# A change to a kernel

A Trainium2 kernel in raw Bass. Each change is traced through the code before it is run; then its result is given, and at the end why.

## The inputs

From the reference program:

~~~python
D_MODEL = 2048
BATCH = 1
SEQ = 256
DEPTH = 1
N_META = 16
RWKV_HEAD = 64
RWKV_HEADS = D_MODEL // RWKV_HEAD
RWKV_DIM = RWKV_HEADS * RWKV_HEAD
DECAY_LORA = 96
ICL_LORA = 96
GATE_LORA = 256
DECAY_SCALE = math.exp(-0.5)
GN_EPS = 64e-5
POOL_WINDOWS = (2, 4, 8, 16)
POOL_GROUPS = len(POOL_WINDOWS)
POOL_DIM = D_MODEL // 2
POOL_GROUP_DIM = POOL_DIM // POOL_GROUPS
N_BRANCHES = 2
RWKV_SPLITS = (RWKV_DIM, RWKV_DIM, RWKV_DIM, DECAY_LORA, ICL_LORA, GATE_LORA)
RWKV_COLS = sum(RWKV_SPLITS)
IN_COLS = RWKV_COLS + POOL_DIM + N_BRANCHES * D_MODEL
PEER_HEADS = 8
PEER_TOPK = 16
N_KEYS = 128
N_EXPERTS = N_KEYS * N_KEYS
PEER_KEY_DIM = 256
PEER_HALF = PEER_KEY_DIM // 2
PEER_BLOCK = 128
DN_ALPHA = (2.0 * DEPTH) ** 0.25
DN_BETA = (8.0 * DEPTH) ** -0.25
LN_EPS = 1e-5
kernel_name = 'hybrid_rwkv7_pool_peer_deepnorm'
_drawn_inputs = setup_inputs
def setup_inputs(seed: int = 0) -> dict:
    key = jax.random.key(seed)
    ks = iter(jax.random.split(key, 40))
    nrm = lambda shape, scale: jax.random.normal(next(ks), shape, jnp.float32) * scale
    uni = lambda shape, lo, hi: jax.random.uniform(next(ks), shape, jnp.float32, lo, hi)
    L, D = DEPTH, D_MODEL
    return {
        'x': nrm((BATCH, SEQ, D), 1.0),
        'meta_tokens': nrm((N_META, D), 1.0),
        'ln_in_g': 1.0 + nrm((D,), 0.05),
        'ln_in_b': nrm((D,), 0.05),
        'w_in': nrm((L, D, IN_COLS), D ** -0.5),
        'mu_shift': uni((L, RWKV_COLS), 0.0, 1.0),
        'w0': uni((L, RWKV_DIM), -4.0, 2.0),
        'w_w2': nrm((L, DECAY_LORA, RWKV_DIM), DECAY_LORA ** -0.5),
        'a0': nrm((L, RWKV_DIM), 0.5),
        'w_a2': nrm((L, ICL_LORA, RWKV_DIM), ICL_LORA ** -0.5),
        'w_g2': nrm((L, GATE_LORA, RWKV_DIM), GATE_LORA ** -0.5),
        'k_k': 0.85 + nrm((L, RWKV_DIM), 0.05),
        'k_a': 1.0 + nrm((L, RWKV_DIM), 0.05),
        'r_k': nrm((L, RWKV_HEADS, RWKV_HEAD), 0.1),
        'gn_g': 1.0 + nrm((L, RWKV_DIM), 0.05),
        'gn_b': nrm((L, RWKV_DIM), 0.05),
        'w_pool': nrm((L, POOL_GROUPS, POOL_GROUP_DIM, POOL_GROUP_DIM), POOL_GROUP_DIM ** -0.5),
        'pool_scale': 1.0 + nrm((L, POOL_DIM), 0.1),
        'b_gate': nrm((L, N_BRANCHES, D), 0.1),
        'w_branch_a': nrm((L, RWKV_DIM, D), RWKV_DIM ** -0.5),
        'w_branch_b': nrm((L, POOL_DIM, D), POOL_DIM ** -0.5),
        'w_out': nrm((L, D, D), DN_BETA * D ** -0.5),
        'ln1_g': 1.0 + nrm((L, D), 0.05),
        'ln1_b': nrm((L, D), 0.05),
        'w_q_peer': nrm((L, D, PEER_HEADS * PEER_KEY_DIM), D ** -0.5),
        'sub_keys': nrm((L, 2, N_KEYS, PEER_HALF), PEER_HALF ** -0.5),
        'u_table': nrm((L, N_EXPERTS, D), D ** -0.5),
        'v_table': nrm((L, N_EXPERTS, D), DN_BETA),
        'ln2_g': 1.0 + nrm((L, D), 0.05),
        'ln2_b': nrm((L, D), 0.05),
    }
def setup_inputs(seed=0):
    import zlib
    import numpy as np
    out = dict(_drawn_inputs(seed))
    spreads = {}
    factors = {}
    for name, (base, spread) in spreads.items():
        noise = np.random.default_rng([zlib.crc32(name.encode()), seed]).standard_normal(out[name].shape)
        drawn = base * np.exp(spread * noise) if base else spread * noise
        out[name] = __import__('jax').numpy.asarray(drawn.astype(out[name].dtype))
    for name, factor in factors.items():
        out[name] = (out[name] * factor).astype(out[name].dtype)
    return out
~~~

## The kernel

This version passes the check below. Parts that the changes do not touch are left out, as marked.

~~~python
import concourse.bass as bass
from concourse import mybir
from contextlib import ExitStack
import numpy as np
F32 = mybir.dt.float32
I32 = mybir.dt.int32
U32 = mybir.dt.uint32
F32R = mybir.dt.float32r
ALU = mybir.AluOpType
ACT = mybir.ActivationFunctionType
AX = mybir.AxisListType
P = 128
D = 2048
KT = D // P
META = 16
SEQ = 256
T = META + SEQ
TT = SEQ // P
HEAD = 64
PAIRS = D // P
CH = 64
NCH = 5
TP = NCH * CH
# ... lines 24 to 34 left out
HEADS = 8
TOPK = 16
N_KEYS = 128
ALPHA = 2.0 ** 0.25
LEVELS = 6
C_ID, C_ONES, C_SCAN, C_SU, C_IU, C_M1, C_IST = 0, 128, 256, 576, 640, 704, 768
# ... lines 41 to 62 left out
class Core:
    def __init__(self, nc, ctx):
        self.nc, self.ctx, self.sems = nc, ctx, []
    def sem(self, name):
        s = self.nc.alloc_semaphore(name)
        self.sems.append(s)
        return s
    def release_sems(self):
# ... lines 71 to 78 stand in the diff
    if not isinstance(value, int) or value > 0:
        eng.wait_ge(sem, value)
def leading_bits(nc, high, x):
    return nc.vector.tensor_copy(high.bitcast(F32R), x)
def rest_bits(eng, low, x, high):
    return eng.tensor_tensor(low.bitcast(F32R), x, high, ALU.subtract)
def split(nc, high, low, x):
    leading_bits(nc, high, x)
    nc.vector.drain()
# ... lines 88 to 91 left out
        mm = nc.tensor.matmul(out, a.bitcast(F32R), b.bitcast(F32R), start=start and n == 0, stop=stop and n == 2)
    return mm
def input_stage(k, w):
    nc = k.nc
    with ExitStack() as ctx:
        xm = k.sb("x_meta", [META, D], ctx=ctx)
        gam = k.sb("ln_in_gamma", [P, D], ctx=ctx)
        bet = k.sb("ln_in_beta", [P, D], ctx=ctx)
        raw = k.sb("raw_vectors", [P, 2, P], ctx=ctx)
        stats = k.sb("ln_stats", [P, 3, 4, 6], ctx=ctx)
        mv = k.sb("ln_mean_var", [P, 3, 2], ctx=ctx)
        rs = k.sb("ln_rstd", [P, 3, 2], ctx=ctx)
        tp = [k.ps(f"turn{i}", [P, 512], ctx) for i in range(4)]
        pv = k.ps("turn_vectors", [P, 256], ctx)
        s_zero, s_rest = k.sem("in_zero"), k.sem("in_rest")
        s_x0, s_const, s_x, s_raw = k.sem("in_x0"), k.sem("in_const"), k.sem("in_x"), k.sem("in_raw")
        s_gb, s_var, s_rstd, s_h = k.sem("in_gamma_beta"), k.sem("in_var"), k.sem("in_rstd"), k.sem("in_h")
        s_turn, s_out, s_pv = k.sem("in_turned"), k.sem("in_evacuated"), k.sem("in_vectors_turned")
        ident = k.const[:, C_ID:C_ID + P]
        tiles = [(xm[:, :], META, 0), (k.h[:, 0, :], P, META), (k.h[:, 1, :], P, META + P)]
        block = ctx.enter_context(nc.Block())
        @block.sync
        def _(sp):
            sp.dma_start(k.h[:, 0, :], w["x"][0, 0:P, :]).then_inc(s_x0, 16)
            sp.dma_start(k.h[:, 1, :], w["x"][0, P:SEQ, :]).then_inc(s_x, 16)
            sp.dma_start(xm[:], w["meta_tokens"]).then_inc(s_x, 16)
            sp.dma_start(gam[:], w["ln_in_g"].rearrange("(a d) -> a d", a=1).to_broadcast((P, D))).then_inc(s_gb, 16)
            sp.dma_start(bet[:], w["ln_in_b"].rearrange("(a d) -> a d", a=1).to_broadcast((P, D))).then_inc(s_gb, 16)
            sp.dma_start(k.const[:], w["consts"]).then_inc(s_const, 16)
            src = w["w_in"][0].rearrange("(k p) c -> p k c", p=P)
            for g in range(4):
                sp.dma_start(k.lora_raw[:, 4 * g:4 * g + 4, :], src[:, 4 * g:4 * g + 4, LORA0:POOL0]).then_inc(k.s_lora_w[g], 16)
        @block.gpsimd
        def _(pool):
# ... lines 126 to 129 left out
            rows = [mu] + [w[n][0].rearrange("(r c) -> r c", c=P) for n in ("w0", "a0", "k_k", "k_a")]
# ... lines 131 to 216 left out
        wh, wt = (k.sb(f"lora_weights{n}", [P, KT, POOL0 - LORA0], ctx=ctx) for n in ("_high", "_rest"))
        pp = [k.ps(f"lora_project{i}", [P, T], ctx) for i in range(len(k.lora_tiles))]
        s_w, s_split = k.s_lora_w, k.sem("lora_split")
        s_mm, s_own, s_mix = k.sem("lora_projected"), k.sem("lora_own"), k.sem("lora_mixed")
        block = ctx.enter_context(nc.Block())
        @block.tensor
        def _(pe):
            for g in range(4):
                pe.wait_ge(s_split, g + 1)
                for i, (c0, n) in enumerate(k.lora_tiles):
                    for kt in range(4 * g, 4 * g + 4):
                        mm = product(nc, pp[i][0:n, :], [x[:, kt, c0 - LORA0:c0 - LORA0 + n] for x in (wh, wt)],
                                     (k.hT_high[:, kt, :], k.hT[:, kt, :]), kt == 0, kt == KT - 1)
                    if g == 3:
                        mm.then_inc(s_mm, 1)
        @block.vector
        def _(dve):
            for g in range(4):
                dve.wait_ge(s_w[g], 16)
                split(nc, *(x[:, 4 * g:4 * g + 4, :] for x in (wh, wt, raw))).then_inc(s_split, 1)
            for i, (_, n) in enumerate(k.lora_tiles):
                dve.wait_ge(s_own, i + 1)
                nc.vector.scalar_tensor_tensor(out=k.lora[0:n, i, 1:T], in0=pp[i][0:n, 0:T - 1], scalar=k.mu_lora[0:n, i:i + 1],
                                               in1=k.lora[0:n, i, 1:T], op0=ALU.mult, op1=ALU.add).then_inc(s_mix, 1)
        @block.scalar
        def _(act):
            for i, (_, n) in enumerate(k.lora_tiles):
                act.wait_ge(s_mm, i + 1)
                nc.scalar.activation(k.lora[0:n, i, :], pp[i][0:n, :], ACT.Copy, scale=k.om_lora[0:n, i:i + 1]).then_inc(s_own, 1)
            for i, f in ((0, ACT.Tanh), (2, ACT.Sigmoid), (3, ACT.Sigmoid)):
                act.wait_ge(s_mix, i + 1)
                n = k.lora_tiles[i][1]
                nc.scalar.activation(k.lora[0:n, i, :], k.lora[0:n, i, :], f)
# ... lines 250 to 261 left out
def rwkv_stage(k, w):
    nc = k.nc
    with ExitStack() as ctx:
        sb = lambda name, shape: k.sb(name, shape, ctx=ctx)
        two = lambda name, shape: [sb(f"{name}{i}", shape) for i in range(2)]
        HK = KT // 2
        raw, wh, wt = ([sb(f"w_in{n}{i}", [P, HK, P]) for i in range(2)] for n in ("", "_high", "_rest"))
# ... lines 269 to 275 left out
        gate, bon = sb("gate", [P, SEQ]), sb("bonus", [P, SEQ])
# ... lines 277 to 298 left out
        ident = k.const[:, C_ID:C_ID + P]
# ... lines 300 to 310 left out
            def step(b, par, lo, hi):
                for name, i in ORDER:
                    if lo <= STAGE[name] <= hi and name in units:
                        units[name](i, b - STAGE[name], (par + STAGE[name]) % 2)
# ... lines 315 to 321 left out
        W = w["w_in"][0].rearrange("(k p) c -> p k c", p=P)
        Wg = w["w_g2"][0].rearrange("(j p) c -> p j c", p=P)
        block = ctx.enter_context(nc.Block())
        @block.sync
        def _(sp):
            def load(b, first=False):
                for u in range(6):
                    if u > 1 or not first:
                        wait(sp, q["split"], b * 6 + u - 1)
                    sp.dma_start(raw[u % 2][:], W[:, u % 2 * HK:u % 2 * HK + HK, bass.ds(b * P + u // 2 * D, P)]).then_inc(q[f"w_in{u % 2}"], 16)
                if not first:
                    wait(sp, q["lora_mm"], b * 3)
                for dst, src in ((ww2[:], w["w_w2"][0][:, bass.ds(b * P, P)]), (wa2[:], w["w_a2"][0][:, bass.ds(b * P, P)]),
                                 (wg2[:], Wg[:, :, bass.ds(b * P, P)])):
                    sp.dma_start(dst, src).then_inc(q["lora_w"], 16)
            load(0, True)
            with sp.Fori(1, PAIRS) as b:
                load(b)
# ... lines 340 to 348 left out
                pool.sem_inc(q["seen"], 1)
# ... lines 350 to 403 left out
                nc.tensor.matmul(low[:, 0:TP], ones, sq[:], start=True, stop=True).then_inc(q["norm"], 1)
# ... lines 405 to 495 left out
                nc.tensor.matmul(var_ps, ones, ysq[:], start=True, stop=True).then_inc(q["var"], 1)
# ... lines 497 to 640 left out
                n.tensor_tensor(xs[:], xs[:], mask(C_IST, NCH), ALU.add).then_inc(q["X"], 1)
# ... lines 642 to 670 left out
                    n.tensor_tensor(xs[:, c0:], xs[:, c0:], c3(inv[2][:, add]), ALU.add).then_inc(q["X"], 1)
# ... lines 672 to 714 left out
def norm_stats(nc, x, n, stats, mv, rs):
    for j in range(4):
        nc.vector.bn_stats(stats[0:n, j, :], x[:, 512 * j:512 * (j + 1)])
    return norm_variance(nc, n, stats, mv, rs)
# ... lines 719 to 739 left out
def row_broadcast(v):
    return v.rearrange("(a d) -> a d", a=1).to_broadcast((P, D))
def pool_stage(k, w):
# ... lines 743 to 745 left out
    with ExitStack() as ctx:
        HK = KT // 2
        raw = k.sb("pool_weights", [P, KT, gd], ctx=ctx)
        wh, wt = ([k.sb(f"pool_weights{n}{i}", [P, KT, gd], ctx=ctx) for i in range(2)] for n in ("_high", "_rest"))
# ... lines 750 to 755 left out
        s_w, s_wm = [k.sem("pool_w0"), k.sem("pool_w1")], k.sem("pool_wm")
        s_split, s_rest = k.sem("pool_split"), k.sem("pool_rest")
        s_u, s_uc, s_pd, s_m, s_y = k.sem("pool_u"), k.sem("pool_uc"), k.sem("pool_d"), k.sem("pool_m"), k.sem("pool_y")
        src = w["w_in"][0].rearrange("(k p) c -> p k c", p=P)
        block = ctx.enter_context(nc.Block())
        @block.sync
        def _(sp):
            for g in range(groups):
                for h in range(2):
                    wait(sp, s_split, 2 * (g - 1) + h + 1)
                    sp.dma_start(raw[:, h * HK:(h + 1) * HK], src[:, h * HK:(h + 1) * HK, POOL0 + g * gd:POOL0 + (g + 1) * gd]).then_inc(s_w[h], 16)
                if g == 0:
                    for h in range(groups):
                        sp.dma_start(wm[:, h, :, :], w["w_pool"][0, h].rearrange("(j p) d -> p j d", p=P)).then_inc(s_wm, 16)
# ... lines 770 to 844 left out
def merge_stage(k, w):
    nc = k.nc
    with ExitStack() as ctx:
        HK = KT // 2
        halves = [(n, h) for n, kts in enumerate((KT, KT, KT, KT // 2)) for h in range(kts // HK)]
        raw, wh, wt = ([k.sb(f"merge_w{n}{i}", [P, HK, P], ctx=ctx) for i in range(2)] for n in ("", "_high", "_rest"))
# ... lines 851 to 853 left out
        ps = [[k.ps(f"merge_ps{i}{n}", [P, 512], ctx) for n in range(4)] for i in range(2)]
        s_w, s_split, s_y = [k.sem(f"merge_w{i}") for i in range(2)], k.sem("merge_split"), k.sem("merge_y_split")
        s_half = k.sem("merge_half")
        s_gate = [k.sem(f"merge_gate{i}") for i in range(2)]
        s_load = k.sem("merge_load")
        s_bias, s_done = k.sem("merge_bias"), [k.sem(f"merge_done{i}") for i in range(2)]
        W = w["w_in"][0].rearrange("(k p) c -> p k c", p=P)
# ... lines 861 to 863 left out
        block = ctx.enter_context(nc.Block())
# ... lines 865 to 903 left out
        def _(act):
            def step(m, first=False):
                wait(act, s_bias, m + 1)
                for i in range(2):
                    for n in range(2):
                        wait(act, s_half, m * 14 + 7 * i + 2 * n + 2)
                        nc.scalar.activation(gt[i][:, n, :], ps[i][n][:, 0:SEQ], ACT.Sigmoid, bias=bias[:, 2 * n + i:2 * n + i + 1]).then_inc(s_gate[i], 1)
            step(0, True)
            with act.Fori(1, STEPS) as m:
                step(m)
# ... lines 914 to 922 left out
            def finish(m, i):
                wait(dve, s_gate[i], m * 2 + 2)
                g = gt[i]
                for n in range(2):
                    wait(dve, s_half, m * 14 + 7 * i + 6 + n)
                    nc.vector.tensor_tensor(g[:, n, :], g[:, n, :], ps[i][2 + n][:, 0:SEQ], ALU.mult)
                nc.vector.drain()
                nc.vector.tensor_tensor(g[:, 0, :], g[:, 0, :], g[:, 1, :], ALU.add)
# ... lines 931 to 960 left out
def out_stage(k, w):
    nc = k.nc
    NB = D // 512
    with ExitStack() as ctx:
        QK = KT // 4
        raw = k.out_raw
        wh, wt = ([k.sb(f"out_w{n}{i}", [P, QK, 512], ctx=ctx) for i in range(2)] for n in ("_high", "_rest"))
        gam, bet = (k.sb(f"ln1_{n}", [P, D], ctx=ctx)[:, :] for n in ("gamma", "beta"))
        stats, mv, rs = k.sb("ln1_stats", [P, TT, 4, 6], ctx=ctx), k.sb("ln1_mv", [P, TT, 2], ctx=ctx), k.sb("ln1_rs", [P, TT, 4], ctx=ctx)
        ps = [[k.ps(f"out_ps{i}{t}", [P, 512], ctx) for t in range(TT)] for i in range(2)]
        tp = [k.ps(f"out_turn{i}", [P, 512], ctx) for i in range(4)]
        s_w, s_gb = k.s_out_w, k.sem("out_gb")
        s_split, s_quarter = k.sem("out_split"), k.sem("out_quarter")
        s_mm = [k.sem("out_mm0"), k.sem("out_mm1")]
        s_ev = [k.sem("out_ev0"), k.sem("out_ev1")]
        s_var, s_rt, s_h, s_tp, s_tc = k.sem("ln1_var"), k.sem("ln1_root"), k.sem("ln1_h"), k.sem("ln1_turn"), k.sem("ln1_turned")
        W = w["w_out"][0].rearrange("(k p) c -> p k c", p=P)
        ident = k.const[:, C_ID:C_ID + P]
        block = ctx.enter_context(nc.Block())
# ... lines 980 to 993 left out
        def _(pe):
            def step(m, first=False):
                for i in range(2):
                    if not first:
                        wait(pe, s_ev[i], m * TT)
                    for q4 in range(4):
                        wait(pe, s_split, m * 8 + 4 * i + q4 + 1)
                        for t in range(TT):
                            for kh in range(QK):
                                kt = q4 * QK + kh
# ... lines 1004 to 1021 left out
        def _(dve):
            def parts(n, quarters):
                for q4 in quarters:
                    if q4 > 1:
                        dve.wait_ge(s_quarter, 3 * n + q4 - 1)
                    elif n:
                        (dve.wait_ge(s_mm[(n - 1) % 2], TT * ((n - 1) // 2 + 1)) if q4 else dve.wait_ge(s_quarter, 3 * n))
                    dve.wait_ge(s_w[q4 % 2], 32 * n + 16 * (q4 // 2) + 16)
                    split(nc, wh[q4 % 2][:], wt[q4 % 2][:], raw[q4 % 2][:]).then_inc(s_split, 1)
            parts(0, range(4))
            for n in range(NB):
                if n < NB - 1:
                    parts(n + 1, range(2))
                for t in range(TT):
                    dve.wait_ge(s_mm[n % 2], n // 2 * TT + t + 1)
                    x = k.h[:, t, n * 512:(n + 1) * 512]
                    nc.vector.scalar_tensor_tensor(out=x, in0=x, scalar=ALPHA, in1=ps[n % 2][t][:], op0=ALU.mult, op1=ALU.add).then_inc(s_ev[n % 2], 1)
                nc.vector.drain()
# ... lines 1040 to 1043 left out
            for t in range(TT):
                norm_variance(nc, P, stats[:, t], mv[:, t], rs[:, t]).then_inc(s_var, 1)
            dve.wait_ge(s_gb, 32)
            for t in range(TT):
                dve.wait_ge(s_rt, t + 1)
                norm_apply(nc, k.h[:, t, :], P, mv[:, t], rs[:, t], gam, bet).then_inc(s_h, 1)
        @block.scalar
        def _(act):
            for t in range(TT):
                act.wait_ge(s_var, t + 1)
                nc.scalar.activation(rs[:, t, 2:3], rs[:, t, 1:2], ACT.Sqrt).then_inc(s_rt, 1)
            for t in range(TT):
# ... lines 1056 to 1064 stand in the diff
        keys, kT = sb("keys", [P, 2, P]), sb("keysT", [P, 2, P])
        qT = [sb(f"queryT{i}", [P, SEQ]) for i in range(2)]
        sc, sc2 = sb("scores", [P, TT, 2, N_KEYS]), sb("scores_left", [P, TT, 2, N_KEYS])
        sv, si = sb("side_best", [P, TT, 2, TOPK]), sb("side_index", [P, TT, 2, TOPK], U32)
        sif = sb("side_index_f", [P, TT, 2, TOPK])
        cand, cand2 = sb("candidates", [P, TT, TOPK, TOPK]), sb("candidates_left", [P, TT, TOPK * TOPK])
        tv, ti = sb("top", [P, TT, TOPK]), sb("top_pos", [P, TT, TOPK], U32)
# ... lines 1072 to 1150 stand in the diff
                d()
                for o in where:
                    v.max_index(index(o)[:, 0:8], value(o)[:, 0:8], values(o))
                    ins = v.match_replace(left(o), value(o)[:, 0:8], values(o), NEG)
                d()
                for o in where:
                    v.max(value(o)[:, 8:16], left(o))
                d()
# ... lines 1159 to 1179 stand in the diff
                v.tensor_copy(pf[:], pij[:])
                d()
                for i in range(2):
                    v.tensor_tensor(hot[:, i], pf[:, i].rearrange("p t (n a) -> p (t n) a", a=1).to_broadcast((P, TT * TOPK, TOPK)),
                                    iota.rearrange("p (a n) -> p a n", a=1).to_broadcast((P, TT * TOPK, TOPK)), ALU.is_equal)
# ... lines 1185 to 1356 stand in the diff
        k = Core(nc, ctx)
        k.lora_tiles = ((LORA0, DECAY_LORA), (LORA0 + DECAY_LORA, ICL_LORA),
                        (POOL0 - GATE_LORA, P), (POOL0 - P, P))
        k.const = k.sb("constants", [P, NCONST])
        k.h = k.sb("h", [P, TT, D])
        k.vec = k.sb("vectors", [P, NVEC, PAIRS])
        k.pool_scale = k.sb("pool_scale_t", [P, POOL_DIM // P])
        k.mu_lora = k.sb("mu_lora", [P, 4])
        k.om_lora = k.sb("one_minus_mu_lora", [P, 4])
# ... lines 1366 to 1372 stand in the diff
            with ExitStack() as early:
                k.lora_raw = k.sb("lora_weights", [P, KT, POOL0 - LORA0], ctx=early)
                k.s_lora_w = [k.sem(f"lora_w{g}") for g in range(4)]
# ... lines 1376 to 1379 left out
            k.ybT = k.sb("ybT", [P, KT // 2, SEQ], ctx=front)
            k.ybT_high = k.sb("ybT_high", [P, KT // 2, SEQ], ctx=front)
            k.pool_tmp = k.sb("pool_tmp", [P, 2, T], ctx=front)
# ... lines 1383 to 1397 stand in the diff
def kernel(**inputs):
    import numpy as _np
    import concourse.bacc as _bacc
# ... lines 1401 to 1410 left out
~~~

## The check

Each version is built for the chip and then run in the instruction-level simulator with its race detector on. The run must end, and the outputs must be finite and agree with the reference within bounds. A version can fail by a data race, a semaphore race, a deadlock, NaN or inf, wrong values, a read of memory that it has not written, or a refusal by the build. The simulator fills memory that was never written with NaN and refuses most reads of bytes that still belong to an earlier tile.

## Change 1, to the kernel above

~~~diff
--- before.py
+++ after.py
@@ -71,8 +71,8 @@
         self.nc.clear_and_free_semaphores(self.sems)
         self.nc.all_engine_barrier()
         self.sems = []
-    def sb(self, name, shape, dt=F32, ctx=None):
-        return (ctx or self.ctx).enter_context(self.nc.sbuf_tensor(name, shape, dt))
+    def sb(self, name, shape, dt=F32, ctx=None, side="left"):
+        return (ctx or self.ctx).enter_context(self.nc.sbuf_tensor(name, shape, dt, side=side))
     def ps(self, name, shape, ctx):
         return ctx.enter_context(self.nc.psum_tensor(name, shape, F32))
 def wait(eng, sem, value):
@@ -1056,9 +1056,14 @@
                 for q4 in range(4):
                     act.wait_ge(s_tp, t * 4 + q4 + 1)
                     nc.scalar.copy(k.h1T[:, 4 * q4:4 * q4 + 4, t * P:(t + 1) * P], tp[q4][:].rearrange("p (j t) -> p j t", t=P)).then_inc(s_tc, 1)
-def router_stage(k, w):
+def route_peer_stage(k, w, out):
     nc = k.nc
     NEG = -3.0e38
+    RU, RV, RD, UNIT = 6, 4, 8, 4
+    SLOTS = TT * HEADS * TOPK
+    UNITS = SLOTS // UNIT
+    PER_HEAD = TOPK // UNIT
+    PER_TILE = UNITS // TT
     with ExitStack() as ctx:
         sb = lambda name, shape, dt=F32: k.sb(name, shape, dt, ctx=ctx)
         wt = [k.query_raw, [sb(f"query_w1{i}", [P, KT, P]) for i in range(2)]]
@@ -1072,79 +1077,174 @@
         pij, pf = sb("top_side_pos", [P, 2, TT, TOPK], U32), sb("top_side_pos_f", [P, 2, TT, TOPK])
         hot = sb("one_hot", [P, 2, TT * TOPK, TOPK])
         ef, ex = sb("expert_sides", [P, 2, TT, TOPK]), sb("expert_f", [P, TT, TOPK])
-        pq = [k.ps(f"query_ps{i}", [P, 512], ctx) for i in range(2)]
-        pk = [k.ps(f"score_ps{i}", [P, 512], ctx) for i in range(2)]
-        pt = k.ps("keys_turn", [P, 512], ctx)
-        names = ("key_in", "key_turn", "key", "q_mm", "q", "s_mm", "s", "scored", "seen")
-        s = {n: k.sem(f"route_{n}") for n in names}
-        s_w = [k.s_query_w, [k.sem(f"route_w1{i}") for i in range(2)]]
+        gsum, grec = sb("gate_sum", [P, HEADS, TT]), sb("gate_rsum", [P, HEADS, TT])
+        ur = [sb(f"up_rows{i}", [P, D]) for i in range(RU)]
+        vr = [sb(f"down_rows{i}", [P, D]) for i in range(RV)]
+        dg = [sb(f"diagonal{i}", [P, P]) for i in range(RD)]
+        dots, weights = sb("dots", [P, SLOTS]), sb("weights", [P, SLOTS])
+        aid = sb("alpha_identity", [P, P])
+        gam, bet = sb("ln2_gamma", [P, D]), sb("ln2_beta", [P, D])
+        y = sb("ln2_y", [P, D])
+        stats, mv, rs = sb("ln2_stats", [P, 4, 6]), sb("ln2_mv", [P, 2]), sb("ln2_rs", [P, 4])
+        acc0 = [k.ps(f"peer_sum{n}", [P, 512], ctx) for n in range(4)]
+        late = [k.ps(f"query_then_peer_sum{n}", [P, 512], ctx) for n in range(4)]
+        acc, pq, pk = (acc0, late), late[0:2], late[2:4]
+        pt = acc0[0]
+        s_wq = [k.s_query_w, [k.sem(f"route_w1{i}") for i in range(2)]]
+        s_key_in, s_key_turn, s_key = k.sem("route_key_in"), k.sem("route_key_turn"), k.sem("route_key")
+        s_qmm, s_q, s_smm, s_s = k.sem("route_q_mm"), k.sem("route_q"), k.sem("route_s_mm"), k.sem("route_s")
+        s_scored, s_idx, s_shift, s_exp, s_gate = k.sem("route_scored"), k.sem("route_idx"), k.sem("route_shift"), k.sem("route_exp"), k.sem("route_gate")
+        s_u = [k.sem(f"up_arrived{i}") for i in range(RU)]
+        s_v = [k.sem(f"down_arrived{i}") for i in range(RV)]
+        s_dot, s_gelu, s_weight, s_diag, s_added = k.sem("peer_dot"), k.sem("peer_gelu"), k.sem("peer_weight"), k.sem("peer_diag"), k.sem("peer_added")
+        s_aid, s_gb, s_var, s_root, s_norm, s_out = k.sem("peer_aid"), k.sem("peer_gb"), k.sem("peer_var"), k.sem("peer_root"), k.sem("peer_norm"), k.sem("peer_out")
         W = w["w_q_peer"][0].rearrange("(k p) c -> p k c", p=P)
         ident = k.const[:, C_ID:C_ID + P]
         iota = k.const[:, C_IOTA:C_IOTA + TOPK]
+        def place(n):
+            t, rest = divmod(n, HEADS * TOPK)
+            return t, rest // TOPK, rest % TOPK
         block = ctx.enter_context(nc.Block())
         @block.sync
         def _(sp):
-            sp.dma_start(keys[:], w["sub_keys"][0].rearrange("s k c -> k s c")).then_inc(s["key_in"], 16)
-            def load(m, first=False):
-                col = sp.snap(m * (4 * P)) if not first else 0
-                for j in range(2):
-                    for i in range(2):
-                        if first and j == 0:
-                            continue
-                        if not first:
-                            wait(sp, s["q_mm"], m * 4 - 3 + 2 * j + i)
-                        sp.dma_start(wt[j][i][:], W[:, :, bass.ds(col + (2 * j + i) * P, P)]).then_inc(s_w[j][i], 16)
-            load(0, True)
-            with sp.Fori(1, HEADS // 2) as m:
-                load(m)
+            sp.dma_start(keys[:], w["sub_keys"][0].rearrange("s k c -> k s c")).then_inc(s_key_in, 16)
+            for h in range(1, HEADS):
+                for i in range(2):
+                    if h > 1:
+                        sp.wait_ge(s_qmm, 2 * (h - 2) + i + 1)
+                    col = (2 * h + i) * P
+                    sp.dma_start(wt[h % 2][i][:], W[:, :, col:col + P]).then_inc(s_wq[h % 2][i], 16)
+            sp.dma_start(gam[:], row_broadcast(w["ln2_g"][0])).then_inc(s_gb, 16)
+            sp.dma_start(bet[:], row_broadcast(w["ln2_b"][0])).then_inc(s_gb, 16)
+            for t in range(TT):
+                for n in range(4):
+                    sp.wait_ge(s_norm, 4 * t + n + 1)
+                    sp.dma_start(out[0, t * P:(t + 1) * P, n * 512:(n + 1) * 512], y[:, n * 512:(n + 1) * 512]).then_inc(s_out, 16)
+            sp.wait_ge(s_out, 16 * 4 * TT)
+        @block.gpsimd
+        def _(pool):
+            for u in range(UNITS + 1):
+                for i in range(UNIT):
+                    if u < UNITS:
+                        n = UNIT * u + i
+                        t, h, j = place(n)
+                        if t == 0 and j == 0:
+                            pool.wait_ge(s_idx, h + 1)
+                        if n >= RU:
+                            pool.wait_ge(s_dot, n - RU + 1)
+                        pool.indirect_dma_start(ur[n % RU][:], None, w["u_table"][0],
+                                                bass.IndirectOffsetOnAxis(ap=k.idx[:, t, h, j:j + 1], axis=0)).then_inc(s_u[n % RU], 16)
+                    if u:
+                        n = UNIT * (u - 1) + i
+                        t, h, j = place(n)
+                        if n >= RV:
+                            pool.wait_ge(s_added, n - RV + 1)
+                        pool.indirect_dma_start(vr[n % RV][:], None, w["v_table"][0],
+                                                bass.IndirectOffsetOnAxis(ap=k.idx[:, t, h, j:j + 1], axis=0)).then_inc(s_v[n % RV], 16)
         @block.tensor
         def _(pe):
-            pe.wait_ge(s["key_in"], 16)
+            pe.wait_ge(s_key_in, 16)
             for i in range(2):
                 mm = nc.tensor.transpose(pt[:, i * P:(i + 1) * P], keys[:, i, :], ident)
-            mm.then_inc(s["key_turn"], 1)
-            pe.wait_ge(s["key"], 1)
-            def step(m, first=False):
-                for j in range(2):
-                    for i in range(2):
-                        wait(pe, s_w[j][i], m * 16 + 16)
-                        if not (first and j == 0):
-                            wait(pe, s["q"], m * 4 + 2 * j - 1 + i)
-                        for kt in range(KT):
-                            mm = nc.tensor.matmul(pq[i][:, 0:SEQ], wt[j][i][:, kt, :], k.h1T[:, kt, :], start=(kt == 0), stop=(kt == KT - 1))
-                        mm.then_inc(s["q_mm"], 1)
-                    for i in range(2):
-                        wait(pe, s["q"], m * 4 + 2 * j + i + 1)
-                        if not (first and j == 0):
-                            wait(pe, s["s"], m * 4 + 2 * j - 1 + i)
-                        for t in range(TT):
-                            mm = nc.tensor.matmul(pk[i][:, t * P:(t + 1) * P], qT[i][:, t * P:(t + 1) * P], kT[:, i, :], start=True, stop=True)
-                        mm.then_inc(s["s_mm"], 1)
-            step(0, True)
-            with pe.Fori(1, HEADS // 2) as m:
-                step(m)
+            mm.then_inc(s_key_turn, 1)
+            def query(h):
+                for i in range(2):
+                    pe.wait_ge(s_wq[h % 2][i], 16 * (h // 2) + 16)
+                    if h:
+                        pe.wait_ge(s_q, 2 * (h - 1) + i + 1)
+                    for kt in range(KT):
+                        mm = nc.tensor.matmul(pq[i][:, 0:SEQ], wt[h % 2][i][:, kt, :], k.h1T[:, kt, :], start=(kt == 0), stop=(kt == KT - 1))
+                    mm.then_inc(s_qmm, 1)
+            def score(h):
+                for i in range(2):
+                    pe.wait_ge(s_q, 2 * h + i + 1)
+                    if h:
+                        pe.wait_ge(s_s, 2 * (h - 1) + i + 1)
+                    for t in range(TT):
+                        mm = nc.tensor.matmul(pk[i][:, t * P:(t + 1) * P], qT[i][:, t * P:(t + 1) * P], kT[:, i, :], start=True, stop=True)
+                    mm.then_inc(s_smm, 1)
+            def begin(t):
+                for n in range(4):
+                    nc.tensor.matmul(acc[t][n][:], aid[:], k.h[:, t, n * 512:(n + 1) * 512], start=True, stop=False, skip_group_check=True)
+            query(0)
+            pe.wait_ge(s_key, 1)
+            score(0)
+            pe.wait_ge(s_aid, 1)
+            begin(0)
+            query(1)
+            score(1)
+            for u in range(UNITS):
+                if u == PER_TILE:
+                    pe.wait_ge(s_q, 2 * HEADS)
+                    pe.wait_ge(s_s, 2 * HEADS)
+                    begin(1)
+                for i in range(UNIT):
+                    n = UNIT * u + i
+                    t = n // (HEADS * TOPK)
+                    pe.wait_ge(s_v[n % RV], 16 * (n // RV) + 16)
+                    pe.wait_ge(s_diag, n + 1)
+                    for c in range(4):
+                        mm = nc.tensor.matmul(acc[t][c][:], dg[n % RD][:], vr[n % RV][:, c * 512:(c + 1) * 512], start=False,
+                                              stop=(n % (HEADS * TOPK) == HEADS * TOPK - 1), skip_group_check=True)
+                    mm.then_inc(s_added, 1)
+                g, r = divmod(u, PER_HEAD)
+                if g + 2 < HEADS:
+                    if r == 0:
+                        query(g + 2)
+                    if r == 1:
+                        score(g + 2)
         @block.scalar
         def _(act):
-            act.wait_ge(s["key_turn"], 1)
-            nc.scalar.copy(kT[:], pt[:, 0:2 * P].rearrange("p (s c) -> p s c", s=2)).then_inc(s["key"], 1)
-            def step(m, first=False):
-                for j in range(2):
-                    for i in range(2):
-                        wait(act, s["q_mm"], m * 4 + 2 * j + i + 1)
-                        if not (first and j == 0):
-                            wait(act, s["s_mm"], m * 4 + 2 * j + i - 1)
-                        nc.scalar.copy(qT[i][:], pq[i][:, 0:SEQ]).then_inc(s["q"], 1)
-                    for i in range(2):
-                        wait(act, s["s_mm"], m * 4 + 2 * j + i + 1)
-                        if not (first and j == 0):
-                            wait(act, s["scored"], m * 2 + j)
-                        nc.scalar.copy(sc[:, :, i, :], pk[i][:, 0:TT * P].rearrange("p (t k) -> p t k", t=TT)).then_inc(s["s"], 1)
-            step(0, True)
-            with act.Fori(1, HEADS // 2) as m:
-                step(m)
+            act.wait_ge(s_key_turn, 1)
+            nc.scalar.copy(kT[:], pt[:, 0:2 * P].rearrange("p (s c) -> p s c", s=2)).then_inc(s_key, 1)
+            def query(h):
+                for i in range(2):
+                    act.wait_ge(s_qmm, 2 * h + i + 1)
+                    if h:
+                        act.wait_ge(s_smm, 2 * (h - 1) + i + 1)
+                    nc.scalar.copy(qT[i][:], pq[i][:, 0:SEQ]).then_inc(s_q, 1)
+            def score(h):
+                for i in range(2):
+                    act.wait_ge(s_smm, 2 * h + i + 1)
+                    if h:
+                        act.wait_ge(s_scored, h)
+                    nc.scalar.copy(sc[:, :, i, :], pk[i][:, 0:TT * P].rearrange("p (t k) -> p t k", t=TT)).then_inc(s_s, 1)
+            def exps(h):
+                act.wait_ge(s_shift, h + 1)
+                nc.scalar.activation(k.gates[:, :, h, :], k.gates[:, :, h, :], ACT.Exp).then_inc(s_exp, 1)
+            def root(t):
+                act.wait_ge(s_var, t + 1)
+                nc.scalar.activation(rs[:, 2:3], rs[:, 1:2], ACT.Sqrt).then_inc(s_root, 1)
+            query(0)
+            score(0)
+            exps(0)
+            query(1)
+            score(1)
+            for u in range(UNITS):
+                g, r = divmod(u, PER_HEAD)
+                if r == 1 and g + 1 < HEADS:
+                    exps(g + 1)
+                act.wait_ge(s_dot, UNIT * u + UNIT)
+                x = dots[:, UNIT * u:UNIT * (u + 1)]
+                nc.scalar.activation(x, x, ACT.Gelu).then_inc(s_gelu, 1)
+                act.wait_ge(s_weight, u + 1)
+                for i in range(UNIT):
+                    n = UNIT * u + i
+                    if n >= RD:
+                        act.wait_ge(s_added, n - RD + 1)
+                    nc.scalar.activation(dg[n % RD][:], ident, ACT.Copy, scale=weights[:, n:n + 1]).then_inc(s_diag, 1)
+                if g + 2 < HEADS:
+                    if r == 1:
+                        query(g + 2)
+                    if r == 2:
+                        score(g + 2)
+                if u == PER_TILE + 2:
+                    root(0)
+            root(1)
         @block.vector
         def _(dve):
             v, d = nc.vector, nc.vector.drain
+            v.tensor_scalar(aid[:], ident, ALPHA, None, ALU.mult).then_inc(s_aid, 1)
             def best16(value, index, values, left, where):
                 for o in where:
                     v.max(value(o)[:, 0:8], values(o))
@@ -1159,21 +1259,20 @@
                 for o in where:
                     v.max_index(index(o)[:, 8:16], value(o)[:, 8:16], left(o))
                 return ins
-            def step(m, j):
-                wait(dve, s["s"], m * 4 + 2 * j + 2)
-                dve.sem_inc(s["seen"], 1)
+            def route(h):
+                dve.wait_ge(s_s, 2 * h + 2)
                 sides = [(t, i) for t in range(TT) for i in range(2)]
                 best16(lambda o: sv[:, o[0], o[1], :], lambda o: si[:, o[0], o[1], :], lambda o: sc[:, o[0], o[1], :],
                        lambda o: sc2[:, o[0], o[1], :], sides)
                 d()
-                v.tensor_copy(sif[:], si[:]).then_inc(s["scored"], 1)
+                v.tensor_copy(sif[:], si[:]).then_inc(s_scored, 1)
                 for t in range(TT):
                     v.tensor_tensor(cand[:, t], sv[:, t, 0, :].rearrange("p (a b) -> p a b", b=1).to_broadcast((P, TOPK, TOPK)),
                                     sv[:, t, 1, :].rearrange("p (a b) -> p a b", a=1).to_broadcast((P, TOPK, TOPK)), ALU.add)
                 d()
                 best16(lambda t: tv[:, t], lambda t: ti[:, t], lambda t: cand[:, t].rearrange("p a b -> p (a b)"), lambda t: cand2[:, t], range(TT))
                 d()
-                v.tensor_copy(k.gates[:, :, bass.ds(m * 2 + j, 1), :].rearrange("p t a n -> p t (a n)"), tv[:])
+                v.tensor_tensor(k.gates[:, :, h, :], tv[:], tv[:, :, 0:1].to_broadcast((P, TT, TOPK)), ALU.subtract).then_inc(s_shift, 1)
                 v.tensor_scalar(pij[:, 0], ti[:], 4, None, ALU.logical_shift_right)
                 v.tensor_scalar(pij[:, 1], ti[:], 15, None, ALU.bitwise_and)
                 d()
@@ -1185,172 +1284,73 @@
                 d()
                 for i in range(2):
                     for t in range(TT):
-                        h = hot[:, i, t * TOPK:(t + 1) * TOPK, :]
-                        v.tensor_tensor(h, h, sif[:, t, i, :].rearrange("p (a n) -> p a n", a=1).to_broadcast((P, TOPK, TOPK)), ALU.mult)
+                        x = hot[:, i, t * TOPK:(t + 1) * TOPK, :]
+                        v.tensor_tensor(x, x, sif[:, t, i, :].rearrange("p (a n) -> p a n", a=1).to_broadcast((P, TOPK, TOPK)), ALU.mult)
                 d()
                 v.tensor_reduce(ef[:].rearrange("p i t n -> p (i t n)"), hot[:].rearrange("p i n c -> p (i n) c"), AX.X, ALU.add)
                 d()
                 v.scalar_tensor_tensor(out=ex[:], in0=ef[:, 0], scalar=float(N_KEYS), in1=ef[:, 1], op0=ALU.mult, op1=ALU.add)
                 d()
-                v.tensor_copy(k.idx[:, :, bass.ds(m * 2 + j, 1), :].rearrange("p t a n -> p t (a n)"), ex[:])
-                d()
-            def steps(m):
-                for j in range(2):
-                    step(m, j)
-            steps(0)
-            with dve.Fori(1, HEADS // 2) as m:
-                steps(m)
-def peer_stage(k, w, out):
-    nc = k.nc
-    GROUPS = TT * HEADS
-    RU, RV, RD = 4, 4, 4
-    with ExitStack() as ctx:
-        sb = lambda name, shape, dt=F32: k.sb(name, shape, dt, ctx=ctx)
-        ur = [sb(f"up_rows{i}", [P, D]) for i in range(RU)]
-        vr = [sb(f"down_rows{i}", [P, D]) for i in range(RV)]
-        dg = [sb(f"diagonal{i}", [P, P]) for i in range(RD)]
-        iu = [sb(f"up_experts{i}", [P, TOPK], I32) for i in range(2)]
-        iv = [sb(f"down_experts{i}", [P, TOPK], I32) for i in range(2)]
-        gat = [sb(f"group_gates{i}", [P, TOPK]) for i in range(2)]
-        dots = [sb(f"dots{i}", [P, TOPK]) for i in range(2)]
-        act_ = [sb(f"weights{i}", [P, TOPK]) for i in range(2)]
-        aid = sb("alpha_identity", [P, P])
-        gam, bet = sb("ln2_gamma", [P, D]), sb("ln2_beta", [P, D])
-        y = sb("ln2_y", [P, D])
-        mx, ss = sb("gate_sum", [P, TT, HEADS]), sb("gate_rsum", [P, TT, HEADS])
-        stats, mv, rs = sb("ln2_stats", [P, 4, 6]), sb("ln2_mv", [P, 2]), sb("ln2_rs", [P, 4])
-        ps = [[k.ps(f"peer_ps{t}{n}", [P, 512], ctx) for n in range(4)] for t in range(TT)]
-        s_u = [k.sem(f"up_arrived{i}") for i in range(RU)]
-        s_v = [k.sem(f"down_arrived{i}") for i in range(RV)]
-        names = ("gather", "idx_u", "idx_v", "dot", "gelu", "weight", "diag", "added", "aid", "gb", "y", "var", "root", "norm", "out", "gate", "exp", "shift")
-        s = {n: k.sem(f"peer_{n}") for n in names}
-        ident = k.const[:, C_ID:C_ID + P]
-        block = ctx.enter_context(nc.Block())
-        def schedule(eng, step):
-            step(0, 0, 0, None)
-            step(1, 1, 0, 0)
-            with eng.Fori(1, HEADS // 2) as m:
-                step(m * 2, 0, 0, 0)
-                step(m * 2 + 1, 1, 0, 0)
-            step(8, 0, 1, 0)
-            with eng.Fori(0, 3) as m:
-                step(m * 2 + 9, 1, 1, 1)
-                step(m * 2 + 10, 0, 1, 1)
-            step(15, 1, 1, 1)
-            step(16, 0, None, 1)
-        @block.sync
-        def _(sp):
-            sp.dma_start(gam[:], row_broadcast(w["ln2_g"][0])).then_inc(s["gb"], 16)
-            sp.dma_start(bet[:], row_broadcast(w["ln2_b"][0])).then_inc(s["gb"], 16)
-            for t in range(TT):
-                sp.wait_ge(s["norm"], t + 1)
-                sp.dma_start(out[0, t * P:(t + 1) * P, :], y[:]).then_inc(s["out"], 16)
-            sp.wait_ge(s["out"], 16 * TT)
-        @block.gpsimd
-        def _(pool):
-            def gather(rows, table, ix, j, arrived):
-                pool.sem_inc(s["gather"], 1)
-                pool.indirect_dma_start(rows[:], None, table, bass.IndirectOffsetOnAxis(ap=ix[:, j:j + 1], axis=0)).then_inc(arrived, 16)
-            def step(g, par, tu, tv):
-                flat = k.idx[:].rearrange("p t h n -> p (t h) n")
-                if tu is not None:
-                    nc.gpsimd.tensor_copy(iu[par][:], flat[:, bass.ds(g, 1), :].rearrange("p a n -> p (a n)")).then_inc(s["idx_u"], 1)
-                if tv is not None:
-                    nc.gpsimd.tensor_copy(iv[par][:], flat[:, bass.ds(g - 1, 1), :].rearrange("p a n -> p (a n)")).then_inc(s["idx_v"], 1)
-                if tu is not None:
-                    wait(pool, s["idx_u"], g + 1)
-                if tv is not None:
-                    wait(pool, s["idx_v"], g)
-                for j in range(TOPK):
-                    if tu is not None:
-                        if not isinstance(g, int) or g * TOPK + j >= RU:
-                            wait(pool, s["dot"], g * TOPK + (j - RU + 1))
-                        gather(ur[j % RU], w["u_table"][0], iu[par], j, s_u[j % RU])
-                    if tv is not None:
-                        if not isinstance(g, int) or (g - 1) * TOPK + j >= RV:
-                            wait(pool, s["added"], (g - 1) * TOPK + (j - RV + 1))
-                        gather(vr[j % RV], w["v_table"][0], iv[par], j, s_v[j % RV])
-            schedule(pool, step)
-        @block.vector
-        def _(dve):
-            v, d = nc.vector, nc.vector.drain
-            v.tensor_scalar(aid[:], ident, ALPHA, None, ALU.mult).then_inc(s["aid"], 1)
+                v.tensor_copy(k.idx[:, :, h, :], ex[:]).then_inc(s_idx, 1)
+            def gate(h):
+                dve.wait_ge(s_exp, h + 1)
+                v.tensor_reduce(gsum[:, h, :], k.gates[:, :, h, :], AX.X, ALU.add)
+                d()
+                v.reciprocal(grec[:, h, :], gsum[:, h, :])
+                d()
+                v.tensor_tensor(k.gates[:, :, h, :], k.gates[:, :, h, :],
+                                grec[:, h, :].rearrange("p (t a) -> p t a", a=1).to_broadcast((P, TT, TOPK)), ALU.mult).then_inc(s_gate, 1)
+            def dot(n):
+                dve.wait_ge(s_u[n % RU], 16 * (n // RU) + 16)
+                v.tensor_tensor_reduce(ur[n % RU][:], ur[n % RU][:], k.h[:, n // (HEADS * TOPK), :], 1.0, 0.0, ALU.mult, ALU.add,
+                                       dots[:, n:n + 1]).then_inc(s_dot, 1)
+            def weigh(u):
+                t, h, j = place(UNIT * u)
+                dve.wait_ge(s_gelu, u + 1)
+                dve.wait_ge(s_gate, h + 1)
+                v.tensor_tensor(weights[:, UNIT * u:UNIT * (u + 1)], dots[:, UNIT * u:UNIT * (u + 1)], k.gates[:, t, h, j:j + UNIT],
+                                ALU.mult).then_inc(s_weight, 1)
             def finish(t):
+                dve.wait_ge(s_added, HEADS * TOPK * (t + 1))
                 if t:
-                    dve.wait_ge(s["out"], 16 * t)
+                    dve.wait_ge(s_out, 16 * 4 * t)
                 for n in range(4):
-                    v.tensor_copy(y[:, n * 512:(n + 1) * 512], ps[t][n][:])
-                d()
-                norm_stats(nc, y[:, :], P, stats, mv, rs).then_inc(s["var"], 1)
-                dve.wait_ge(s["root"], t + 1)
-                norm_apply(nc, y[:, :], P, mv, rs, gam, bet).then_inc(s["norm"], 1)
-            def step(g, par, tu, tv):
-                if tu is not None:
-                    if not isinstance(g, int) or g >= 2:
-                        wait(dve, s["diag"], (g - 1) * TOPK)
-                    x = k.gates[:].rearrange("p t h n -> p (t h) n")[:, bass.ds(g, 1), :].rearrange("p a n -> p (a n)")
-                    v.tensor_copy(gat[par][:], x).then_inc(s["gate"], 1)
-                    for j in range(TOPK):
-                        wait(dve, s_u[j % RU], g * (16 * TOPK // RU) + 16 * (j // RU + 1))
-                        v.tensor_tensor_reduce(ur[j % RU][:], ur[j % RU][:], k.h[:, tu, :], 1.0, 0.0, ALU.mult, ALU.add,
-                                               dots[par][:, j:j + 1]).then_inc(s["dot"], 1)
-                    wait(dve, s["gelu"], g + 1)
-                    v.tensor_tensor(act_[par][:], dots[par][:], gat[par][:], ALU.mult).then_inc(s["weight"], 1)
-                if isinstance(g, int) and g in (HEADS, GROUPS):
-                    wait(dve, s["added"], g * TOPK)
-                    if g == HEADS:
-                        dve.wait_ge(s["gb"], 32)
-                    finish(g // HEADS - 1)
-            g = k.gates[:].rearrange("p t h n -> p (t h) n")
-            flat = lambda x: x[:].rearrange("p t h -> p (t h)")
-            v.tensor_copy(flat(mx), g[:, :, 0])
-            d()
-            wide = lambda x: x[:].rearrange("p t (h n) -> p (t h) n", n=1).to_broadcast((P, TT * HEADS, TOPK))
-            v.tensor_tensor(g, g, wide(mx), ALU.subtract).then_inc(s["shift"], 1)
-            dve.wait_ge(s["exp"], 1)
-            v.tensor_reduce(flat(mx), g, AX.X, ALU.add)
-            d()
-            v.reciprocal(flat(ss), flat(mx))
-            d()
-            v.tensor_tensor(g, g, wide(ss), ALU.mult)
-            d()
-            schedule(dve, step)
-        @block.scalar
-        def _(act):
-            def step(g, par, tu, tv):
-                if tv is not None:
-                    wait(act, s["weight"], g)
-                    for j in range(TOPK):
-                        if not isinstance(g, int) or (g - 1) * TOPK + j >= RD:
-                            wait(act, s["added"], (g - 1) * TOPK + (j - RD + 1))
-                        nc.scalar.activation(dg[j % RD][:], ident, ACT.Copy, scale=act_[1 - par][:, j:j + 1]).then_inc(s["diag"], 1)
-                if tu is not None:
-                    wait(act, s["dot"], g * TOPK + TOPK)
-                    nc.scalar.activation(dots[par][:], dots[par][:], ACT.Gelu).then_inc(s["gelu"], 1)
-                if isinstance(g, int) and g in (HEADS, GROUPS):
-                    act.wait_ge(s["var"], g // HEADS)
-                    nc.scalar.activation(rs[:, 2:3], rs[:, 1:2], ACT.Sqrt).then_inc(s["root"], 1)
-            act.wait_ge(s["shift"], 1)
-            nc.scalar.activation(k.gates[:], k.gates[:], ACT.Exp).then_inc(s["exp"], 1)
-            schedule(act, step)
-        @block.tensor
-        def _(pe):
-            pe.wait_ge(s["aid"], 1)
-            for t in range(TT):
+                    v.tensor_copy(y[:, n * 512:(n + 1) * 512], acc[t][n][:])
+                d()
+                norm_stats(nc, y[:, :], P, stats, mv, rs).then_inc(s_var, 1)
+                dve.wait_ge(s_root, t + 1)
+                dve.wait_ge(s_gb, 32)
+                scale, p = rs[:, 2:3], rs[:, 3:4]
+                v.tensor_scalar(p, scale, scale, rs[:, 0:1], ALU.mult, ALU.mult)
+                d()
+                v.tensor_scalar(p, p, -0.5, 1.5, ALU.mult, ALU.add)
+                d()
+                v.tensor_tensor(scale, scale, p, ALU.mult)
+                d()
                 for n in range(4):
-                    nc.tensor.matmul(ps[t][n][:], aid[:], k.h[:, t, n * 512:(n + 1) * 512], start=True, stop=False, skip_group_check=True)
-            def step(g, par, tu, tv):
-                if tv is None:
-                    return
-                last = isinstance(g, int) and g in (HEADS, GROUPS)
-                for j in range(TOPK):
-                    wait(pe, s_v[j % RV], (g - 1) * (16 * TOPK // RV) + 16 * (j // RV + 1))
-                    wait(pe, s["diag"], (g - 1) * TOPK + j + 1)
-                    for n in range(4):
-                        mm = nc.tensor.matmul(ps[tv][n][:], dg[j % RD][:], vr[j % RV][:, n * 512:(n + 1) * 512], start=False,
-                                              stop=(last and j == TOPK - 1), skip_group_check=True)
-                    mm.then_inc(s["added"], 1)
-            schedule(pe, step)
+                    c = slice(n * 512, (n + 1) * 512)
+                    v.tensor_scalar(y[:, c], y[:, c], mv[:, 0:1], scale, ALU.subtract, ALU.mult)
+                    d()
+                    v.tensor_tensor(y[:, c], y[:, c], gam[:, c], ALU.mult)
+                    d()
+                    v.tensor_tensor(y[:, c], y[:, c], bet[:, c], ALU.add).then_inc(s_norm, 1)
+            route(0)
+            gate(0)
+            for u in range(UNITS):
+                g, r = divmod(u, PER_HEAD)
+                for i in range(UNIT):
+                    dot(UNIT * u + i)
+                    if i == 0 and u:
+                        weigh(u - 1)
+                if g + 1 < HEADS:
+                    if r == 0:
+                        route(g + 1)
+                    if r == 1:
+                        gate(g + 1)
+                if u == PER_TILE + 2:
+                    finish(0)
+            weigh(UNITS - 1)
+            finish(1)
 def program(nc, w, out):
     ctx = ExitStack()
     with ctx:
@@ -1366,7 +1366,7 @@
         k.idx = k.sb("experts", [P, TT, HEADS, TOPK], I32)
         k.gates = k.sb("gates", [P, TT, HEADS, TOPK])
         with ExitStack() as front:
-            k.yaT = k.sb("yaT", [P, KT, SEQ], ctx=front)
+            k.yaT = k.sb("yaT", [P, KT, SEQ], side="right")
             k.hT = k.sb("hT", [P, KT, T], ctx=front)
             k.hT_high = k.sb("hT_high", [P, KT, T], ctx=front)
             k.lora = k.sb("lora", [P, 4, T], ctx=front)
@@ -1383,15 +1383,14 @@
             pool_stage(k, w)
             k.mT = k.sb("mergedT", [P, KT, SEQ], ctx=front)
             k.mT_high = k.sb("mergedT_high", [P, KT, SEQ], ctx=front)
-            k.out_raw = [k.sb(f"out_w{i}", [P, 4, 512], ctx=front) for i in range(2)]
+            k.out_raw = [k.sb(f"out_w{i}", [P, 4, 512], side="right") for i in range(2)]
             k.s_out_w = [k.sem(f"out_w{i}") for i in range(2)]
             k.query_raw = [x[:].rearrange("p a (b c) -> p (a b) c", c=P) for x in k.out_raw]
             k.s_query_w = [k.sem(f"query_w{i}") for i in range(2)]
             merge_stage(k, w)
             k.h1T = k.yaT
             out_stage(k, w)
-            router_stage(k, w)
-        peer_stage(k, w, out)
+        route_peer_stage(k, w, out)
 _INS = ["x", "meta_tokens", "ln_in_g", "ln_in_b", "w_in", "mu_shift", "w0", "w_w2", "a0", "w_a2", "w_g2", "k_k", "k_a", "r_k",
         "gn_g", "gn_b", "w_pool", "pool_scale", "b_gate", "w_branch_a", "w_branch_b", "w_out", "ln1_g", "ln1_b", "w_q_peer",
         "sub_keys", "u_table", "v_table", "ln2_g", "ln2_b"]
~~~

### Trace

1. Hunks in order.
- `sb` gains `side`.
- `router_stage` and `peer_stage` become `route_peer_stage`. `RU, RV, RD, UNIT = 6, 4, 8, 4`, `SLOTS`=256, `UNITS`=64, `PER_HEAD`=4, `PER_TILE`=32.
- PSUM: `acc0` has 4 banks and `late` has 4. `pt = acc0[0]`, `pq = late[0:2]`, `pk = late[2:4]`.
- New semaphore set, with Fori loops replaced by Python loops on all five engines.
- DVE: `route` keeps the body, writes shifted gates and `k.idx[:, :, h, :]`; `gate`, `dot` and `weigh` are new, and `finish` is changed.
- `program`: `yaT` and `out_raw` go to the right side and outlive `front`. The stage is called after `front` closes.

2. Space, in KiB per partition. h 16, yaT 16, out_raw 16, query_w1 16, ur 48, vr 32, dg 4, gamma+beta+y 24, keys+kT 2, qT 2, scores 4, side arrays about 0.75, candidates 4, hot 4, dots+weights 2, aid 0.5, idx+gates 2. That is about 193. The constants are roughly 4 or 5 and the vectors are small, which gives about 199 against about 208. The exact value of `NCONST` is in a line left out. No overflow shows. PSUM uses 4+4 = 8 banks of 2 KiB, exactly full. Semaphores: 35 new ones against 37 removed.

3. Lifetimes. `k.h1T = k.yaT` and `k.query_raw` (views of `out_raw`) are entered on `k.ctx`, so closing `front` leaves them. `wt[0]` gets head 0 under `k.s_query_w`, and `pe.wait_ge(s_wq[h % 2][i], 16 * (h // 2) + 16)` asks 16 for h=0, 16 for h=1, 32 for h=2. SP reloads head h after `s_qmm >= 2*(h-2)+i+1`, which is the last reader of that buffer. Closed.

4. Can bank `acc0[0]` be overwritten while ACT copies the keys? `begin(0)` follows `pe.wait_ge(s_key, 1)`, which the copy increments. `aid` is guarded by `s_aid`. Can `begin(1)` hit live `pq`/`pk`? It waits for `s_q` 16 and `s_s` 16, so every evacuation is complete. The start=True matmuls cover all 512 columns, so the bank's written bits are set before the start=False additions. Closed.

5. Row buffers. Gather n=6 waits `s_dot >= 1`, so dot(0) is done with `ur[0]`. Gather v n=4 waits `s_added >= 1`. `dg` for n=8 waits `s_added >= 1`. Each waits for the last reader of its slot, and one DMA is in flight per semaphore. Closed.

6. Index and gate data. Pool waits `s_idx >= h+1` at t=0, j=0 of each head, and DVE then writes only later heads. Gates: route writes, `s_shift`, ACT Exp, `s_exp`, reduce, drain, reciprocal, drain, multiply, `s_gate`. `weigh` waits `s_gate >= h+1` and `s_gelu >= u+1`, covering the same-engine read that the Trainium skill's Vector page warns is stale without a semaphore or intervening operation. The removed trailing `d()` after `k.idx` leaves `gate` or a dot next, neither of which touches `k.idx` or writes `ex`. `sc` is rewritten by ACT only after `s_scored >= h`. Closed.

7. Progress of the first units.
- Prologue: PE query 0, score 0; ACT evacuates both; DVE route(0) gives `s_shift`=1; ACT `exps(0)`; DVE gate(0).
- DVE u=0: dots 0..3, route(1), which needs `s_s` 4. ACT runs query(1), score(1) before its loop, and score(1) needs only `s_scored` 1 from route(0).
- ACT u=0: `s_dot >= 4`, Gelu, then `act.wait_ge(s_weight, u + 1)` = 1. That is `weigh(0)`, issued by DVE at u=1 after dot(4).

So ACT of unit u depends on DVE of unit u+1. DVE must therefore not wait, within unit u, for anything ACT does after its `s_weight` wait of unit u.

8. That rule applied to head work. `gate(h)` runs at DVE u=4h-3 and waits `s_exp >= h+1`. `exps(h)` stands at ACT u=4h-3 before the `s_dot` wait, after ACT unit 4h-4, whose `weigh(4h-4)` is issued at DVE u=4h-3, i=0, ahead of `gate(h)`. Fine. `route(h)` at DVE u=4h-4 needs score(h), done at the end of ACT u=4h-6, which needs `weigh(4h-6)` at DVE u=4h-5. Fine. PE query(h) follows the additions of unit 4h-8, and ACT query(h) is at 4h-7. PE score(h) is at 4h-7, ACT's at 4h-6. Fine. Pool at unit u, i=3 waits `s_added >= 4u-4`, i.e. slots through unit u-2, whose weigh was issued at DVE u-1. Fine.

9. The tile boundary. Does `finish(0)` obey the same rule? DVE at `u == PER_TILE + 2` = 34:
- dots 136..139, with `weigh(33)` after dot 136; `s_weight` becomes 34, `s_dot` 140.
- g=8, so no route or gate.
- `finish(0)`: waits `s_added >= 128`. Slots up to 127 belong to unit 31; weigh(31) was issued at u=32, so this is met. It copies `acc0` to `y`, raises `s_var` to 1, then executes `dve.wait_ge(s_root, t + 1)` = 1.

10. Who raises `s_root`? Only ACT `root(t)`. `root(0)` stands at the end of ACT iteration 34, under `if u == PER_TILE + 2`. In that iteration ACT waits `s_dot >= 140` (met), runs Gelu, then waits `s_weight >= 35`. The 35th increment is `weigh(34)`, and the DVE line is `if i == 0 and u: weigh(u - 1)`, so it is issued at u=35 after dot(140). DVE is still inside u=34.

11. Could another path release one of the two? Is `weigh(34)` issued elsewhere? `weigh(UNITS - 1)` after the loop is weigh(63). Does any other increment reach `s_weight` or `s_root`? The only increments are in `weigh` and `root`. ACT's stream is in order, and the wait precedes `root(0)` on the same sequencer; nothing moves the Sqrt ahead. DVE is in order too. The cycle is therefore: DVE waits for `s_root`=1 from ACT, ACT waits for `s_weight`=35 from DVE. It holds on every schedule.

12. The other end. `finish(1)` comes after `weigh(63)`, so ACT can finish unit 63 and run `root(1)`; that place is sound. SP's output waits `s_norm` 1..8 and the `s_out` wait of 64 are consistent, but the stuck `finish(0)` never raises `s_norm`, so SP also stays waiting.

13. Weighing. No race, stale read or space fault was found; the unseen constants leave a small doubt about space. The certain fault is the circular wait at unit 34 between `finish(0)` and `root(0)`. The forecast is that the run stops there without completing: a deadlock.

Verdict before the run: it deadlocks (chance of passing: 3 in 100).

### Result

The version deadlocked.

~~~text
DeadlockException: Deadlock detected!
simulate(): machine quiescent with 21 timeline(s) still parked — deadlock:
  Core 0: ACT waits for DVE, DVE waits for ACT.
  The program has branches, so an instruction said to be still to come may never run.
  Core 0: ACT is stuck at I-12213 (EventSemaphore, just before kernel.py:1235): peer_weight (Sem163) is 34 and must be >= 35. DVE I-13521 (TensorTensor, kernel.py:1311) would add 1, but comes 30 instructions after I-13490, where DVE is stuck; 29 more instructions would add to it.
  Core 0: DVE is stuck at I-13490 (EventSemaphore, just before kernel.py:1324): peer_root (Sem169) is 0 and must be >= 1. ACT I-12222 (Activation, kernel.py:1217) would add 1, but comes 6 instructions after I-12213, where ACT is stuck; 1 more instruction would add to it.
  Core 0: PL is stuck at I-8925 (RegisterMove, just before kernel.py:1142): peer_added (Sem165) is 136 and must be >= 137. PE I-11017 (Matmult, kernel.py:1187) would add 1, but comes 3 instructions after I-11014, where PE is stuck; 119 more instructions would add to it.
  Core 0: PE is stuck at I-11014 (Matmult, kernel.py:1187): peer_diag (Sem164) is 136 and must be >= 137. ACT I-12214 (Activat
~~~

## Trying a fix

Steps 9 to 11 found it: `peer_weight` 34 of 35 is ACT's wait in unit 34, and `peer_root` 0 of 1 is DVE's in `finish(0)`. Pool and PE only follow; PE's line is cut. The repair must run `root(0)` before that `s_weight` wait.

~~~diff
--- before.py
+++ after.py
@@ -1228,4 +1228,6 @@
                 x = dots[:, UNIT * u:UNIT * (u + 1)]
                 nc.scalar.activation(x, x, ACT.Gelu).then_inc(s_gelu, 1)
+                if u == PER_TILE + 2:
+                    root(0)
                 act.wait_ge(s_weight, u + 1)
                 for i in range(UNIT):
@@ -1239,6 +1241,4 @@
                     if r == 2:
                         score(g + 2)
-                if u == PER_TILE + 2:
-                    root(0)
             root(1)
         @block.vector
~~~

In unit 34 ACT then needs only `s_dot` 140 and `s_var` 1. DVE gives both before its `s_root` wait, and the 128 additions behind `s_var` need only diagonals ACT has already issued. `root(0)` frees DVE for `weigh(34)`. `finish(1)` waits for the four stores of `y`, and `root(1)` is unchanged. No buffer or semaphore is added. What remains is a fault in the second tile or the final normalisation that the stop hid. Chance of passing: 90 in 100.

The patched version passed the check.

The run confirms the patch: it passed the simulator check (the patched version was not run on a chip). It cures the fault, since the Sqrt then depends on nothing that DVE issues later. It gives up no part of the change. ACT holds unit 34's diagonals until `s_var` rises, but DVE issues `weigh(34)` only after `finish(0)` anyway.

"The repair must run `root(0)` before that `s_weight` wait" is too strong: calling `finish(0)` under `if u == PER_TILE + 3:`, after `weigh(34)`, would also break the cycle.

## Why change 1 failed

The deciding rule comes from the code: both waits block in program order, so the two queues may not each wait for a reply that stands behind the other's wait. The Trainium skill's page Debugging Trainium Hangs lists unsatisfiable waits as a cause of hangs, so a chip would hang too (not run).

In the kernel before the change, DVE at step 8 incremented `s["weight"]` before `finish`. ACT's `s["var"]` wait came after waits that DVE had already served.

The trace in hindsight. Steps 9 and 10 decided it, and they hold; step 7 had already given the rule that the code breaks. Recounted: `s_dot` 140, `s_weight` 34, slot 127 in unit 31, and 35 new semaphores against 37 removed all hold.

The result confirms steps 9 to 11. The counts of 137 that PE and Pool wait for both belong to slot 136, in unit 34, behind the stuck ACT. The 29 more instructions that the message counts after `weigh(34)` are `weigh(35)` to `weigh(63)`.

Step 2 rested partly on `NCONST`, which is left out. The build's success and the patched version's pass settle the space doubt.

To carry over. When a per-unit software pipeline has one engine issue unit u's result only in its unit u+1, check every extra handshake between the two: either the partner's reply stands before its wait for that delayed result, or the first engine issues that result before it waits for the reply.
